# A change to a kernel

A Trainium2 kernel in raw Bass. Each change is traced through the code before it is run; then its result is given, and at the end why.

## The inputs

From the reference program:

~~~python
D_MODEL = 1024
BATCH = 1
SEQ = 256
DEPTH = 2
N_A_LAYERS = DEPTH // 2
N_B_LAYERS = DEPTH - N_A_LAYERS
POOL_WINDOWS = (2, 4, 8, 16)
N_POOL_GROUPS = len(POOL_WINDOWS)
POOL_GROUP = D_MODEL // N_POOL_GROUPS
HEAD_DIM = 128
N_HEADS = D_MODEL // HEAD_DIM
MOBA_BLOCK = 256
MOBA_TOPK = 3
Q_CHUNK = 64
D_FF = ((8 * D_MODEL // 3 + 255) // 256) * 256
ROPE_THETA = 10000.0
EPS = 1e-6
N_SUBLAYERS = 3
N_MOD = 3 * N_SUBLAYERS
MACARON_WEIGHT = 0.5
DEPTH_2 = 1
CHUNK = 64
Q_BLOCK = 128
SSM_WIDTH = 1024
SSM_GROUP = 16
SSM_GROUPS = SSM_WIDTH // SSM_GROUP
SSM_STATE = 64
DT_MIN = 1e-3
DT_MAX = 1e-1
MLA_HEADS = 16
QK_NOPE = 64
QK_ROPE = 32
V_HEAD = 64
Q_LORA = 256
KV_LORA = 256
MLA_WIDTH = MLA_HEADS * V_HEAD
ROPE_BASE = 10000.0
IN_SPLITS = (SSM_WIDTH, SSM_WIDTH, Q_LORA, KV_LORA, QK_ROPE, MLA_WIDTH, D_MODEL, D_MODEL)
IN_WIDTH = sum(IN_SPLITS)
_drawn_inputs = setup_inputs
def setup_inputs(seed=0):
    out = dict(first_inputs(seed))
    for name, value in second_inputs(seed + 1).items():
        if name != "x":
            out[name + "_2"] = value
    return out
def setup_inputs(seed=0):
    import zlib
    import numpy as np
    out = dict(_drawn_inputs(seed))
    spreads = {}
    factors = {'kv_norm': 5.585,
     'k_norm': 8.0,
     'q_norm': 8.0,
     'b_ada_2': 5.838,
     'g_pre_2': 8.0,
     'ssm_log_dt_2': 31.88,
     'ssm_a_re_2': 64.0,
     'ssm_a_im_2': 24.328,
     'ssm_b_re_2': 36.48,
     'ssm_b_im_2': 36.208,
     'ssm_c_re_2': 35.024,
     'ssm_c_im_2': 37.456,
     'b_glu_2': 64.0,
     'g_q_norm_2': 8.0,
     'g_kv_norm_2': 8.0,
     'g_post_2': 64.0}
    for name, (base, spread) in spreads.items():
        noise = np.random.default_rng([zlib.crc32(name.encode()), seed]).standard_normal(out[name].shape)
        drawn = base * np.exp(spread * noise) if base else spread * noise
        out[name] = __import__('jax').numpy.asarray(drawn.astype(out[name].dtype))
    for name, factor in factors.items():
        out[name] = (out[name] * factor).astype(out[name].dtype)
    return out
~~~

## The kernel

This version passes the check below. Parts that the changes do not touch are left out, as marked.

~~~python
from contextlib import ExitStack
import numpy as np
import concourse.bass as bass
from concourse import mybir
F32 = mybir.dt.float32
F32R = mybir.dt.float32r
I32 = mybir.dt.int32
ALU = mybir.AluOpType
ACT = mybir.ActivationFunctionType
AX = mybir.AxisListType.X
P = 128
D = 1024
KT = D // P
T = 256
FFN_TILES = 22
# ... lines 16 to 24 left out
UNIT, N_UNITS = {}, 0
for _name, _n in PHASES:
    UNIT[_name] = N_UNITS
# ... lines 28 to 36 left out
M_LAYER = [0, 88]
M_KV, M_2 = 72, 160
N_MOD = 184
# ... lines 40 to 46 stand in the diff
    OWNER += {"x": ["d", "a"], "y": ["a", "d"]}.get(_who, [_who] * 2) * (_n // 2) + [_who] * (_n % 2)
TILE_UNITS = {"pool": None, "qup": ("qup", 0, 2), "kvup": ("kvup", 0, 3)}
FINISHED, _parts = {}, 0
# ... lines 50 to 80 left out
NCH = T // STEP
CH = 8
LAGS = STEP + 1
OUT_AT = [1, 3, 6, 8, 11]
V_AT = {2: (0, 1, 2, 3), 5: (4, 5), 10: (6, 7)}
# ... lines 86 to 92 stand in the diff
    return TILE["att2+zm"] + 2 * g
LATE = (1, 2, 3)
LATE_STAGE = {1: 2, 2: 3, 3: 6}
def head_unit(f, n):
    return (UNIT["head2"] if f == 2 else FFN_BASE[f]) + n
def g_unit(f, j):
    return (head_unit(f, 0) if j < 2 else FFN_BASE[f]) + (2 * j if j < 2 else 3 * j - (2 if f in LATE else 1))
# ... lines 100 to 105 left out
def rows_before(stage):
    return KT * sum(n not in LATE_STAGE.values() for n in range(stage))
def build_program(nc, stream, gstream, c_rows_d, k_tab_d, vecs_d, cons_d, mask2_d, band_d, xin, pos_d, ssm_bw, ssm_bn, ssm_c, out):
    with ExitStack() as ctx:
        def sb(name, shape, dt=F32):
            return ctx.enter_context(nc.sbuf_tensor(name, shape, dt))
        def sem(name):
            return ctx.enter_context(nc.semaphore(name))
# ... lines 114 to 123 left out
        a_hi, a_lo = as_hi[:, :, 0:T], as_lo[:, :, 0:T]
# ... lines 125 to 133 left out
        coef = sb("coef", [P, 9, 32])
        mods = sb("mods", [P, N_MOD])
        eps_root = sb("eps_root", [P, 1])[:]
        att_s = sb("att_s", [P, 2, 16])
# ... lines 138 to 146 left out
        def region(kb, shape):
            return region_at(kb * 256, shape)
        rx = region(36, [T])
# ... lines 150 to 158 left out
        t_buf = region(56, [KT, T])
# ... lines 160 to 193 left out
            return gel_pairs[:, f // 2, 0, (f % 2) * T:(f % 2 + 1) * T]
        def gel_at(f):
            return gel_pairs[:, f // 2, 1, (f % 2) * T:(f % 2 + 1) * T]
# ... lines 197 to 209 stand in the diff
            return nc.dram_tensor(name, shape, F32, kind="Internal").ap()
        a_dram = scratch("a_dram", (32, 2 * P))
        w_dram = scratch("w_dram", (STEP - 1, KT, P, P))
# ... lines 213 to 218 stand in the diff
        used = sem("used")
        g_quarter = [[sem(f"g_quarter{i}{q}") for q in range(4)] for i in range(2)]
        g_done = sem("g_done")
# ... lines 222 to 226 left out
        c_in, mask_in, out_st = sem("c_in"), sem("mask_in"), sem("out_st")
        a_turned, a_copied, a_stored, a_in = sem("a_turned"), sem("a_copied"), sem("a_stored"), sem("a_in")
        bw_in, w_made, w_stored, ba_in = sem("bw_in"), sem("w_made"), sem("w_stored"), sem("ba_in")
        ca_done, bn_in, k_done, k_copied = sem("ca_done"), sem("bn_in"), sem("k_done"), sem("k_copied")
        k_made, k_stored, tt_clear, tt_in = sem("k_made"), sem("k_stored"), sem("tt_clear"), sem("tt_in")
        u_stored, u_in, gel_stored, gel_in = sem("u_stored"), sem("u_in"), sem("gel_stored"), sem("gel_in")
# ... lines 233 to 239 stand in the diff
        shift_cols, sq_pair, scaled_done, late_hh = sem("shift_cols"), sem("sq_pair"), sem("scaled_done"), sem("late_hh")
        shifts_out = sem("shifts_out")
        dve_s, act_s, pool_s = sem("dve_s"), sem("act_s"), sem("pool_s")
# ... lines 243 to 254 left out
        af_done, ah_done, al_done = sem("af_done"), sem("ah_done"), sem("al_done")
# ... lines 256 to 259 left out
        bu_done, bu_free, zz_done = sem("bu_done"), sem("bu_free"), sem("zz_done")
        y_done, gel_done, gv_done = sem("y_done"), sem("gel_done"), sem("gv_done")
        zm_done, glm_done = sem("zm_done"), sem("glm_done")
        zero_cols = sem("zero_cols")
        fin_done = sem("fin_done")
        done_sem = {"used": used, "part": part_done}
        def wait_tile(eng, o):
            which, n = FINISHED[o]
            eng.wait_ge(done_sem[which], n)
        def wait_freed(eng, o):
            who, n = freed_count(o)
            eng.wait_ge(freed[who], n)
        def vec(name, a=0, n=1):
            return vecs[:, VEC[name] + a:VEC[name] + a + n]
        def con(name, n):
            return cons[:, CON[name]:CON[name] + n]
        ident, ones = con("ident", P), con("ones", P)
        cos1, sin1 = con("cos1", T), con("sin1", T)
        STAGE = [(M_LAYER[0], 8 + M_LAYER[0], ("norm_g", 0)), (24, 32, ("norm_g", 8)), (48, 56, ("norm_g", 16)),
                 (88, 96, ("norm_g", 24)), (M_KV, M_KV + 8, ("kv_norm", 0)), (112, 120, ("norm_g", 32)),
                 (136, 144, ("norm_g", 40)), (M_2, M_2 + 8, ("g_pre", 0))]
        N_STAGES = len(STAGE)
# ... lines 282 to 285 left out
        def load_unit(sp, u, slot, i=0):
# ... lines 287 to 289 left out
        def split_hi(act, u, i=0):
            act.wait_ge(landed[u % LAND], i * (16 * 12 // LAND) + 16 * (u // LAND + 1))
            if u >= RING:
                act.wait_ge(used, i * 12 + (u - RING + 1))
            nc.scalar.copy(w_hi[:, u % RING], land[:, u % LAND]).then_inc(hi_done, 1)
        def split_lo(dve, u, i=0):
            dve.wait_ge(hi_done, i * 12 + (u + 1))
            nc.vector.tensor_tensor(w_lo[:, u % RING], land[:, u % LAND], w_hi[:, u % RING].bitcast(F32),
                                    ALU.subtract).then_inc(lo_done, 1)
        def products(pe, outs, pairs, start=True, stop=True, **kw):
            last = None
            for n, (lh, ll, rh, rl) in enumerate(pairs):
                first, end = start and n == 0, stop and n == len(pairs) - 1
                nc.tensor.matmul(outs, lh, rh, start=first, stop=False, **kw)
                nc.tensor.matmul(outs, lh, rl, start=False, stop=False, **kw)
                last = nc.tensor.matmul(outs, ll, rh, start=False, stop=end, **kw)
            return last
        def w_tile(u, a, n):
            return w_hi[:, u % RING, a:a + n], w_lo[:, u % RING, a:a + n]
        block = ctx.enter_context(nc.Block())
        @block.sync
        def _(sp):
# ... lines 312 to 318 left out
            def units(name, n):
# ... lines 320 to 397 left out
            sp.dma_start(con("mask", 3 * P), mask2_d).then_inc(mask_in, 16)
            units("lat", 4)
            units("kr", 1)
# ... lines 401 to 404 left out
            units("u", 6)
            units("qup", 4)
# ... lines 407 to 412 stand in the diff
            sp.wait_ge(tt_clear, 1)
            k_rows = k_dram.rearrange("f (j g p) m -> g p (f j) m", j=4, g=2)
# ... lines 415 to 439 left out
            for k in range(4):
# ... lines 441 to 443 left out
                sp.wait_ge(gel_done, 2 * k + 2)
# ... lines 445 to 450 left out
                load_unit(sp, u, u % LAND)
                u += 1
# ... lines 453 to 466 stand in the diff
                for k in range(KT):
                    pe.wait_ge(sq_done, KT * n + k + 1)
                    m = nc.tensor.matmul(nrm[:, 0:T], ones, t_buf[:, k], start=(k == 0), stop=(k == KT - 1))
                m.then_inc(nrm_done, 1)
            def keep_busy(n, rows=cos1, n_out=7):
                for _ in range(n):
                    nc.tensor.matmul(yT[n_out], ones, rows, start=True, stop=True)
            def column_unit(u, o, hi, lo, split_sem=None, before=0, n_out=P):
                wait_bank(pe, o)
                pe.wait_ge(lo_done, u + 1)
                for k in range(KT):
                    if split_sem is not None:
                        pe.wait_ge(split_sem, before + k + 1)
                    pair = (*w_tile(u, k * n_out, n_out), hi[:, k], lo[:, k])
                    m = products(pe, tiles[0:n_out, o % 2, 0:T], [pair], start=(k == 0), stop=(k == KT - 1))
                m.then_inc(used, 1)
            def first_units(u, outs, hi, lo, before, fresh=(0, 1, 2), paired=True, between=None):
# ... lines 484 to 488 left out
                pe.wait_ge(lo_done, u + (2 if paired else 1))
# ... lines 490 to 493 left out
                for c in range(2 if paired else 1, 3):
                    pe.wait_ge(lo_done, u + c + 1)
# ... lines 496 to 510 left out
            def late_columns(u, o, hi, lo, sem_, before, late=1):
                early = KT - late
                for c in range(2):
                    wait_bank(pe, o + c)
                    pe.wait_ge(lo_done, u + c + 1)
                    for k in range(early):
                        if c == 0:
                            pe.wait_ge(sem_, before + k + 1)
                        products(pe, tiles[:, (o + c) % 2, 0:T], [(*w_tile(u + c, k * P, P), hi[:, k], lo[:, k])],
                                 start=(k == 0), stop=False)
                for c in range(2):
                    for k in range(early, KT):
                        if c == 0:
                            pe.wait_ge(sem_, before + k + 1)
                        m = products(pe, tiles[:, (o + c) % 2, 0:T],
                                     [(*w_tile(u + c, k * P, P), hi[:, k], lo[:, k])], start=False, stop=(k == KT - 1))
                    m.then_inc(used, 1)
# ... lines 528 to 692 left out
            for part, bank_done in enumerate((v_bank, k_bank)):
                for k in range(KT):
# ... lines 695 to 698 left out
                    for tt in range(2):
                        rows = (x_hi[:, k, tt * P:(tt + 1) * P], x_lo[:, k, tt * P:(tt + 1) * P])
# ... lines 701 to 757 left out
            def o_rows(h):
# ... lines 759 to 768 left out
                m.then_inc(used, 1)
# ... lines 770 to 794 left out
            for h in range(3, HEADS_1):
# ... lines 796 to 798 left out
                o_rows(h - 3)
                values1(h)
            for h in range(HEADS_1 - 3, HEADS_1):
                o_rows(h)
# ... lines 803 to 809 stand in the diff
                    pe.wait_ge(ca_done, STEP)
                for jj in range(4):
                    for r in range(2):
                        m = nc.tensor.matmul(acc4[32 * jj:32 * jj + 32, 3, 64 * f:64 * f + 64], bn[:, r, 4 * f + jj],
# ... lines 814 to 817 left out
            for f in range(KT):
                lag_step(f)
# ... lines 820 to 825 stand in the diff
                for k in range(2):
                    pe.wait_ge(lsq_done, 2 * q + k + 1)
                    m = nc.tensor.matmul(nrm[:, q * T:(q + 1) * T], ones, lat_sq[:, 2 * q + k], start=(k == 0),
                                         stop=(k == 1))
            m.then_inc(lsum_done, 1)
            for n in range(2, 6):
                column_unit(UNIT["u"] + n, TILE["u"] + n, x_hi, x_lo)
            for n in range(4):
                u = UNIT["qup"] + n
                pe.wait_ge(lo_done, u + 1)
                if n == 0:
                    pe.wait_ge(al_done, 2)
                for pair in range(2):
# ... lines 839 to 844 left out
                    m.then_inc(used if pair else part_done, 1)
            def kvup_unit(n):
                u = UNIT["kvup"] + n
                pe.wait_ge(lo_done, u + 1)
                if n == 0:
                    pe.wait_ge(al_done, 4)
# ... lines 851 to 865 left out
                m.then_inc(used, 1)
            for n in range(3):
                kvup_unit(n)
            def beside(g):
                if g < 0:
                    for n in range(2):
                        column_unit(UNIT["u2"] + n, TILE["u2"] + n, x_hi, x_lo)
# ... lines 873 to 878 stand in the diff
            def state_in(f):
                if f == 0:
# ... lines 881 to 884 left out
                for jj in range(4):
                    for r in range(2):
                        for g in range(2):
                            rows, c = slice(64 * g, 64 * g + 64), r * T + jj * NCH
# ... lines 889 to 891 left out
            def state_out(f):
                if f == 0:
                    pe.wait_ge(tt_in, 16 * 2 * STEP)
                if f % 2 == 0:
                    pe.wait_ge(zz_done, f // 2 + 1)
                if f >= 2:
                    pe.wait_ge(gel_done, f - 1)
                z = ssm_z[(f // 2) % 2]
                for jj in range(4):
                    j, jz = 4 * f + jj, 4 * (f % 2) + jj
                    for g in range(2):
                        rows = slice(64 * g, 64 * g + 64)
# ... lines 904 to 918 left out
            late_columns(UNIT["glu"], TILE["glu"], a_hi, a_lo, al_done, 12, 2)
            for n in range(2, 16):
                column_unit(UNIT["glu"] + n, TILE["glu"] + n, a_hi, a_lo)
# ... lines 922 to 935 stand in the diff
            def link(ins):
                chain[0] += 1
                ins.then_inc(act_s, 1)
                act.wait_ge(act_s, chain[0])
# ... lines 940 to 942 left out
            def squares(n, ready, last_unit=None, beside=None):
                nc.scalar.activation(eps_root, con("eps", 1), ACT.Sqrt)
                for k in range(KT):
                    ready(k)
                    nc.scalar.square(t_buf[:, k], x[:, k]).then_inc(sq_done, 1)
                    if beside is not None and k < KT - 1:
                        split_hi(act, beside + k)
                act.wait_ge(nrm_done, n + 1)
                nc.scalar.activation(rx, nrm[:, 0:T], ACT.Sqrt, bias=con("eps", 1), scale=1.0 / D).then_inc(rt_done, 1)
# ... lines 952 to 958 left out
            def norm_hi_tile(stage, k, t, hi):
                act.wait_ge(t_done, rows_before(stage) + k + 1)
                nc.scalar.activation(hi[:, k], t[:, k], ACT.Identity,
                                     bias=coef[:, stage, 8 + k:9 + k]).then_inc(xh_done, 1)
            def late_rows(f, stage, n, ready, before=None, after=None):
                nc.scalar.activation(eps_root, con("eps", 1), ACT.Sqrt)
                for k in range(KT):
                    ready(k)
                    nc.scalar.activation(late_in[f][0][:, k, 0:T], x[:, k], ACT.Identity,
                                         scale=coef[:, stage, k:k + 1]).then_inc(xh_done, 1)
# ... lines 969 to 979 stand in the diff
                    nc.scalar.activation(eps_root, con("eps", 1), ACT.Silu)
            def late_shifts(f, j, i, per, a=0, n=2):
                act.wait_ge(used, i * 3 * per + ((u_unit(f, j) if a + n > 1 else g_unit(f, j)) + 1))
                b = 2 * (j % 2) + a
                nc.scalar.copy(shift_s[:, j % 2, a:a + n], quad[:, b:b + n, T]).then_inc(shifts_out, 1)
            def late_silu(f, j, i, per):
                act.wait_ge(shifts_out, i * per + ((FFN_TILES + 1) * LATE.index(f) + j + 1))
                act.wait_ge(scaled_done, i * per + (FFN_TILES * LATE.index(f) + j + 1))
                nc.scalar.activation(gate_up[:, j % 2, 0], gate_up[:, j % 2, 0], ACT.Silu,
                                     bias=shift_s[:, j % 2, 0:1]).then_inc(silu_done, 1)
            def late_hi(f, j, i, per):
                nd = OWNER[:TILE[f"ffn{f}"]].count("d")
                act.wait_ge(freed["d"], i * per + (nd + j + 1))
                act.wait_ge(used, i * 3 * per + (FFN_BASE[f] + 3 * j) if j or per else head_unit(f, 0))
                nc.scalar.copy(h_hi[:, j % 2], gate_up[:, j % 2, 1]).then_inc(late_hh, 1)
# ... lines 995 to 1029 left out
            def key_steps(part, m):
# ... lines 1031 to 1036 left out
                elif (part, m) == (1, 0):
                    nc.scalar.activation(q_r[:, 0], q_r[:, 0], ACT.Sqrt, bias=con("eps", 1),
                                         scale=1.0 / HEAD_DIM).then_inc(k_rooted, 1)
                elif part == 1 and m >= 2 or part == 2 and m < 2:
                    act.wait_ge(k_factor, 1)
                    n = 4 * (part - 1) + m - 2
                    for c, tt, head in cols[4 * n:4 * n + 4]:
                        nc.scalar.activation(k_raw[:, tt, head], k_raw[:, tt, head], ACT.Identity,
                                             scale=q_r[:, 0, c:c + 1]).then_inc(k_scaled, 1)
# ... lines 1046 to 1067 left out
            def evacuate(o, src, dst, func=ACT.Copy, **kw):
                wait_tile(act, o)
                nc.scalar.activation(dst, src, func, **kw).then_inc(freed["a"], 1)
            def tile_of(name, n):
                return tiles[:, (TILE[name] + n) % 2, 0:T]
            def exps(n, g, ws, scale):
                sm, pt = ws[g % 2]
                act.wait_ge(mx_done, n + 1)
                for h in range(2):
                    for qt, cols in SEEN:
                        r = 2 * qt + h
                        nc.scalar.activation(sm[:, h, cols], sm[:, h, cols], ACT.Exp, bias=att_s[:, g % 2, 4 + r:5 + r],
                                             scale=scale, accum_out=att_s[:, g % 2, 8 + r:9 + r]).then_inc(ex_done, 1)
# ... lines 1081 to 1153 left out
            def q_root(half):
                act.wait_ge(q_sums, half + 1)
                c = 3 * P + 8 * half
                nc.scalar.activation(q_r[:, 0, 8 * half:8 * half + 8], nrm[:, c:c + 8], ACT.Sqrt, bias=con("eps", 1),
                                     scale=1.0 / HEAD_DIM).then_inc(q_roots, 1)
            def exp_head(h):
                act.wait_ge(shift1, h + 1)
                for qt, cols in ((0, slice(0, P)), (1, slice(P, 3 * P))):
                    nc.scalar.activation(sm1[:, h % 4, cols], sm1[:, h % 4, cols], ACT.Exp,
                                         bias=att1_s[:, 1, h % 2, qt:qt + 1], scale=q_r[:, 1, 2 * h + qt:2 * h + qt + 1],
                                         accum_out=att1_s[:, 2, h % 2, qt:qt + 1]).then_inc(exp1, 1)
# ... lines 1165 to 1204 left out
            squares(6, lambda k: act.wait_ge(x_upd, 4 * KT + k + 1), UNIT["lat"] + 3)
            norm_hi(7)
            act.wait_ge(k_done, 1)
            nc.scalar.copy(ksb.rearrange("p f m -> p (f m)"), acc4[:, 3]).then_inc(k_copied, 1)
            next_unit = [UNIT["lat"] + 4]
            def ahead(n=1):
                for _ in range(n):
                    if next_unit[0] < N_UNITS:
                        split_hi(act, next_unit[0])
                        next_unit[0] += 1
            for n in range(4):
                evacuate(TILE["lat"] + n, third if n == 2 else tile_of("lat", n), lat_raw[:, n])
                ahead()
                wait_freed(act, TILE["lat"] + n)
                nc.scalar.square(lat_sq[:, n], lat_raw[:, n]).then_inc(lsq_done, 1)
            wait_tile(act, TILE["kr"])
            nc.scalar.copy(kr_buf[64:96, 0], tile_of("kr", 0)[64:96])
            nc.scalar.copy(kr_buf[64:96, 1], tile_of("kr", 0)[96:P]).then_inc(freed["a"], 1)
            ahead()
            def u_evacuate(name, n, f):
# ... lines 1225 to 1236 stand in the diff
                        nc.scalar.copy(a_hi[:, k], lat_n[:, k]).then_inc(ah_done, 1)
            for n in range(4):
                ahead()
# ... lines 1240 to 1305 left out
            for n in range(KT):
                if n >= 2:
                    act.wait_ge(gv_done, n - 1)
                evacuate(TILE["glu"] + 2 * n, tile_of("glu", 2 * n), sig_t[:, n % 2], ACT.Sigmoid,
                         bias=vec("b_glu", 8 + n))
                if n < KT - 1:
                    ahead(2)
                if n >= 1:
                    act.wait_ge(gv_done, n)
                    nc.scalar.copy(x_hi[:, n - 1], gel_at(n - 1)).then_inc(xh_done, 1)
            act.wait_ge(gv_done, KT)
            nc.scalar.copy(x_hi[:, 7], gel_at(7)).then_inc(xh_done, 1)
            ahead(2)
            nc.scalar.activation(eps_root, con("eps", 1), ACT.Sqrt)
            for n in range(KT):
# ... lines 1321 to 1333 stand in the diff
            blocks = [G_PRE]
            V = nc.vector
            def link(ins):
                chain[0] += 1
                ins.then_inc(dve_s, 1)
                dve.wait_ge(dve_s, chain[0])
            def g_part(b, q, vector, i=0):
                rows = g_land[:, b % 2, q]
                dve.wait_ge(g_quarter[b % 2][q], i * 16 + 16 * (b // 2 + 1))
                V.scalar_tensor_tensor(out=rows, in0=rows, scalar=1.0, in1=c_rows[vector], op0=ALU.mult, op1=ALU.mult,
                                       accum_out=mods[:, bass.ds(i * 8 + (4 * b + q), 1)]).then_inc(g_done, 1)
# ... lines 1345 to 1347 left out
            def hidden(f, j, i, per):
# ... lines 1349 to 1354 left out
                if j >= 2 or per:
                    dve.wait_ge(used, i * 12 + (FFN_BASE[f] + 3 * (j - 2) + 4 + 1))
# ... lines 1357 to 1371 left out
            def late_hidden(f, j, i, per):
                nd = OWNER[:TILE[f"ffn{f}"]].count("d")
                dve.wait_ge(silu_done, i * per + (FFN_TILES * f + j + 1))
                V.scalar_tensor_tensor(out=gate_up[:, j % 2, 1], in0=gate_up[:, j % 2, 1],
                                       scalar=shift_s[:, j % 2, 1:2], in1=gate_up[:, j % 2, 0],
                                       op0=ALU.add, op1=ALU.mult).then_inc(freed["d"], 1)
# ... lines 1378 to 1388 left out
            def late_rows(f, stage, n):
                hi, lo = late_in[f]
                for k in range(KT):
                    dve.wait_ge(xh_done, KT * stage + k + 1)
                    V.scalar_tensor_tensor(out=lo[:, k, 0:T], in0=x[:, k], scalar=coef[:, stage, k:k + 1],
                                           in1=hi[:, k, 0:T].bitcast(F32), op0=ALU.mult,
                                           op1=ALU.subtract).then_inc(xl_done, 1)
                for k in range(0, KT, 2):
# ... lines 1397 to 1405 stand in the diff
                if isinstance(weight, float):
                    link(V.tensor_scalar(coef[:, stage, 16:24], coef[:, stage, 24:32], 1.0, weight, ALU.add, ALU.mult))
                else:
                    link(V.scalar_tensor_tensor(out=coef[:, stage, 16:24], in0=coef[:, stage, 24:32], scalar=1.0,
                                                in1=weight, op0=ALU.add, op1=ALU.mult))
            def norm_coef(stage):
                sh, sc, (gname, g0) = STAGE[stage]
                dve.wait_ge(g_done, 4 * blocks[0])
                link(V.tensor_tensor(coef[:, stage, 24:32], mods[:, sc:sc + 8], vec("bias", sc, 8), ALU.add))
                link(V.scalar_tensor_tensor(out=coef[:, stage, 0:8], in0=coef[:, stage, 24:32], scalar=1.0,
                                            in1=vec(gname, g0, 8), op0=ALU.add, op1=ALU.mult))
                V.tensor_tensor(coef[:, stage, 8:16], mods[:, sh:sh + 8], vec("bias", sh, 8),
                                ALU.add).then_inc(coef_done, 1)
                dve.wait_ge(coef_done, stage + 1)
            def root(n):
                dve.wait_ge(rt_done, n + 1)
                link(V.reciprocal(rx, rx))
# ... lines 1423 to 1427 left out
            def norm_tile(stage, k, t, factor=rx):
                V.scalar_tensor_tensor(out=t[:, k], in0=x[:, k], scalar=coef[:, stage, k:k + 1], in1=factor,
                                       op0=ALU.mult, op1=ALU.mult).then_inc(t_done, 1)
            def norm_lo(stage, k, t, hi, lo):
                n = stage
                dve.wait_ge(xh_done, KT * n + k + 1)
                dve.wait_ge(t_done, rows_before(stage) + k + 1)
                V.scalar_tensor_tensor(out=lo[:, k], in0=t[:, k], scalar=coef[:, stage, 8 + k:9 + k],
                                       in1=hi[:, k].bitcast(F32), op0=ALU.add, op1=ALU.subtract).then_inc(xl_done, 1)
            def update(k, src, stage, signal):
                V.scalar_tensor_tensor(out=x[:, k], in0=src, scalar=coef[:, stage, 16 + k:17 + k], in1=x[:, k],
                                       op0=ALU.mult, op1=ALU.add).then_inc(signal, 1)
# ... lines 1440 to 1454 left out
            def out_part(n):
# ... lines 1456 to 1741 left out
            for k in range(KT):
                if k < KT - 2:
                    dve.wait_ge(y_bank, 9 + k // 2 + 1)
                else:
                    dve.wait_ge(used, UNIT["o"] + HEADS_1)
# ... lines 1747 to 1751 left out
            def ahead(n=1):
                for _ in range(n):
                    if next_unit[0] < N_UNITS:
                        split_lo(dve, next_unit[0])
                        next_unit[0] += 1
            def a_part(k, src, ah, signal):
                dve.wait_ge(ah_done, ah)
                V.tensor_tensor(a_lo[:, k], src, a_hi[:, k].bitcast(F32), ALU.subtract).then_inc(signal, 1)
# ... lines 1760 to 1762 left out
            ahead(3)
            dve.wait_ge(k_copied, 1)
            for f in range(KT):
                m = V.scalar_tensor_tensor(out=ksb[:, f, 0:16], in0=con("eye16", 16), scalar=vec("ssm_d", f),
                                           in1=ksb[:, f, 0:16], op0=ALU.mult, op1=ALU.add)
            m.then_inc(k_made, 1)
# ... lines 1769 to 1775 stand in the diff
                    ahead()
                if n == 2:
                    dve.wait_ge(lrt_done, 1)
                    for q, (name, k0) in enumerate((("g_q", 0), ("g_kv", 2))):
                        half = rh[:, q * T:(q + 1) * T]
                        link(V.reciprocal(half, half))
                        for k in range(2):
                            V.scalar_tensor_tensor(out=lat_n[:, k0 + k], in0=lat_raw[:, k0 + k], scalar=vec(name, k),
                                                   in1=half, op0=ALU.mult, op1=ALU.mult).then_inc(af_done, 1)
# ... lines 1785 to 1788 left out
                if n == 4:
# ... lines 1790 to 1793 left out
                    V.tensor_tensor(kr_buf[96:P, 0], rope_t[R, 0, 0], rope_t[R, 0, 1], ALU.add).then_inc(kr_done, 1)
            def q2_turn(g):
                o = TILE["qup"] + g
                wait_tile(dve, o)
                V.tensor_tensor(q2[:, 2 * g:2 * g + 2], tiles[:, o % 2].rearrange("p (h t) -> p h t", h=2),
                                q_tab.unsqueeze(1).to_broadcast([P, 2, T]), ALU.mult).then_inc(freed["d"], 1)
# ... lines 1800 to 1830 left out
            def ssm_part(n):
# ... lines 1832 to 1854 left out
                else:
                    rows = lambda t: t.rearrange("p (j c) -> p j c", c=NCH)[:, :, 0:NCH - 1]
# ... lines 1857 to 1872 left out
            for i, (nm, n) in enumerate(GATES):
# ... lines 1874 to 1877 left out
                if nm == "glm":
                    wait_freed(dve, TILE["glm"] + n)
# ... lines 1880 to 1886 left out
            for n in range(KT):
                wait_tile(dve, TILE["glu"] + 2 * n + 1)
                wait_freed(dve, TILE["glu"] + 2 * n)
                V.scalar_tensor_tensor(out=gel_at(n), in0=tiles[:, (TILE["glu"] + 2 * n + 1) % 2, 0:T],
                                       scalar=vec("b_glu", n), in1=sig_t[:, n % 2], op0=ALU.add,
                                       op1=ALU.mult).then_inc(freed["d"], 1)
                wait_freed(dve, TILE["glu"] + 2 * n + 1)
# ... lines 1894 to 1896 left out
                for k in range(max(n - 1, 0), n if n < KT - 1 else KT):
                    dve.wait_ge(xh_done, KT * N_STAGES + k + 1)
                    V.tensor_tensor(x_lo[:, k], gel_at(k), x_hi[:, k].bitcast(F32), ALU.subtract).then_inc(xl_done, 1)
            ahead(2)
            for n in range(KT):
                wait_tile(dve, TILE["brs"] + n)
                V.tensor_tensor(gel_at(n), tiles[:, (TILE["brs"] + n) % 2, 0:T], gs_t[:, n],
                                ALU.mult).then_inc(freed["d"], 1)
                wait_freed(dve, TILE["brs"] + n)
                V.tensor_tensor(mrg[:, n], mrg[:, n], gel_at(n), ALU.add).then_inc(af_done, 1)
                if n < KT - 1:
                    ahead()
                if n:
# ... lines 1910 to 1926 stand in the diff
            G = nc.gpsimd
            def link(ins):
                chain[0] += 1
                ins.then_inc(pool_s, 1)
                pool.wait_ge(pool_s, chain[0])
            def cmul(out_, a, b, tmp, last=None):
# ... lines 1933 to 1941 left out
                else:
                    m.then_inc(last, 1)
# ... lines 1944 to 2041 left out
def columns(w):
    k, n = w.shape
    return w.reshape(k // P, P, n // P, P).transpose(2, 1, 0, 3).reshape(n // P, P, -1)
def turned(w):
    return np.concatenate([w, w[..., -16:], w[..., -32:-16]], axis=-1)
def ffn_units(f, w_in, w_out):
    gate_up, rows = columns(w_in), w_out.reshape(FFN_TILES, P, D)
# ... lines 2049 to 2057 left out
def constants():
# ... lines 2059 to 2078 left out
    rows, t = np.arange(P)[:, None], np.arange(T)[None, :]
# ... lines 2080 to 2091 left out
def kernel(**inp):
# ... lines 2093 to 2097 left out
    parts = [
# ... lines 2099 to 2108 left out
        a["w_kv_up_2"][0].reshape(2, P, 4, 512).transpose(2, 1, 0, 3).reshape(4, P, -1),
        columns(w_in2[:, 768:1024]),
        columns(w_in2[:, 2592:3616]),
        columns(w_in2[:, 1024:2048]),
        columns(a["w_br_mla_2"][0]),
        columns(w_in2[:, 4640:5664]),
# ... lines 2115 to 2121 stand in the diff
    gstream = np.concatenate([blocks(a["ada_w"][0]), blocks(a["kv_ada_w"]), blocks(a["ada_w"][1]),
                              blocks(a["w_ada_2"][0])])
    bias = np.concatenate([a["ada_b"][0], a["kv_ada_b"], a["ada_b"][1], a["b_ada_2"][0]])
    states = lambda v: v.reshape(32, P).T
# ... lines 2126 to 2148 left out
    arrays = {
        "stream": stream, "gstream": gstream, "c_rows": np.concatenate([a["c"], a["c_2"]]),
        "k_tab": k_tab, "vecs": vecs, "cons": cons, "mask2": mask2, "band": band,
        "x_t": a["x"][0].T.reshape(KT, P, T).transpose(1, 0, 2),
        "pos": np.tile(a["positions_2"], (64, 1)).astype(np.int32), "ssm_bw": ssm_bw,
        "ssm_bn": ssm_bn, "ssm_c": ssm_c,
    }
    arrays = {name: np.ascontiguousarray(v) for name, v in arrays.items()}
# ... lines 2157 to 2163 stand in the diff
~~~

## The check

Each version is built for the chip and then run in the instruction-level simulator with its race detector on. The run must end, and the outputs must be finite and agree with the reference within bounds. A version can fail by a data race, a semaphore race, a deadlock, NaN or inf, wrong values, a read of memory that it has not written, or a refusal by the build. The simulator fills memory that was never written with NaN and refuses most reads of bytes that still belong to an earlier tile.

## Change 1, to the kernel above

~~~diff
--- before.py
+++ after.py
@@ -40,7 +40,7 @@
 TILES = [("ffn0", 22, "d"), ("pool", 8, "d"), ("ffn1", 22, "d"), ("ffn2", 22, "d"),
          ("ffn3", 22, "d"), ("lat", 4, "a"), ("kr", 1, "a"),
          ("u", 6, "a"), ("qup", 8, "d"), ("kvup", 12, "a"), ("u2", 2, "a"), ("att2+zm", 16, "x"), ("zs", 8, "a"),
-         ("brm", 8, "a"), ("glm", 8, "a"), ("gls", 8, "a"), ("glu", 16, "y"), ("brs", 8, "d"), ("out", 8, "a")]
+         ("brm", 8, "a"), ("glm", 8, "a"), ("gls", 8, "a"), ("glu", 16, "y"), ("brs", 8, "d")]
 TILE, OWNER = {}, []
 for _name, _n, _who in TILES:
     TILE[_name] = len(OWNER)
@@ -86,7 +86,6 @@
 Y_AT = [8, 14, 20, 26]
 HI_AT = {19: (0, 1, 2, 3), 26: (4, 5)}
 GATES = [(_name, _n) for _name in ("zs", "brm", "glm", "gls") for _n in range(KT)]
-LAST = [(0, 4), (4, 6), (6, 8)]
 def zm_tile(n):
     return TILE["att2+zm"] + 2 * n + 1
 def att2_tile(g):
@@ -197,13 +196,15 @@
         zs_t = region(40, [KT, T])
         mrg = region(48, [KT, T])
         gs_t = region(16, [KT, T])
-        o_raw = region(8, [KT, T])
+        o_rows, post_row = region(8, [2, D]), region(56, [D])
+        out_sums, out_part, out_root = att_s[:, 0, 0:4], att_s[:, 1, 0:2], att_s[:, 1, 2:4]
         acc4 = ctx.enter_context(nc.psum_tensor("acc4", [P, 4, 512], F32))
         quad = ctx.enter_context(nc.psum_tensor("quad", [P, 4, 512], F32))
         tiles, nrm, av_bank = quad[:, 0:2], quad[:, 2], quad[:, 3]
         yT = [acc4[:, n // 2, (n % 2) * T:(n % 2 + 1) * T] for n in range(KT)]
         y_out = [nrm, av_bank]
         third = acc4[:, 0, 0:T]
+        x_turned = [av_bank, acc4[:, 1], acc4[:, 2], acc4[:, 0]]
         late_sum = acc4[:, 3, 0:T]
         qacc = [acc4[:, h % 4, (h // 4) * T:(h // 4 + 1) * T] for h in range(HEADS_1)]
         def scratch(name, shape):
@@ -213,6 +214,7 @@
         u_dram = scratch("u_dram", (KT, P, T))
         k_dram = scratch("k_dram", (KT, P, STEP * 16))
         g_dram = scratch("g_dram", (KT, P, T))
+        post_dram = scratch("post_dram", (P, KT))
         landed = [sem(f"landed{i}") for i in range(LAND)]
         hi_done = sem("hi_done")
         lo_done = sem("lo_done")
@@ -233,7 +235,9 @@
         freed = {"d": sem("freed_d"), "a": sem("freed_a")}
         part_done = sem("part_done")
         x_upd = sem("x_upd")
-        sq_sum = sem("sq_sum")
+        x_turn, x_home = sem("x_turn"), sem("x_home")
+        post_made, post_stored, post_in = sem("post_made"), sem("post_stored"), sem("post_in")
+        out_bank, out_rooted, out_weighed = sem("out_bank"), sem("out_rooted"), sem("out_weighed")
         sq_done, nrm_done, rt_done = sem("sq_done"), sem("nrm_done"), sem("rt_done")
         t_done, xh_done, xl_done = sem("t_done"), sem("xh_done"), sem("xl_done")
         silu_done, hh_done, h_done = sem("silu_done"), sem("hh_done"), sem("h_done")
@@ -407,6 +411,8 @@
             sp.wait_ge(k_made, 1)
             sp.dma_start(k_dram.rearrange("f c m -> c f m"), ksb).then_inc(k_stored, 16)
             units("kvup", 4)
+            sp.wait_ge(post_made, 1)
+            sp.dma_start(post_dram, coef[:, 8, 0:8]).then_inc(post_stored, 16)
             units("u2", 2)
             units("zm", 4)
             sp.wait_ge(k_stored, 16)
@@ -453,14 +459,23 @@
                 sp.wait_ge(gel_stored, 128 * (k + 1))
                 sp.dma_start(gel_pairs[:, k, 1].rearrange("p (f t) -> p f t", f=2),
                              g_dram[2 * k:2 * k + 2].rearrange("f c t -> c f t")).then_inc(gel_in, 16)
+            sp.wait_ge(zz_done, 4)
+            sp.wait_ge(post_stored, 16)
+            sp.dma_start(post_row, post_dram.rearrange("c k -> (c k)").unsqueeze(0).to_broadcast([P, D])).then_inc(post_in, 16)
             for u in range(u, N_UNITS):
                 load_unit(sp, u, u % LAND)
-            for n, (a, b) in enumerate(LAST):
-                sp.wait_ge(fin_done, n + 1)
-                sp.dma_start(out[:, a:b], x[:, a:b]).then_inc(out_st, 16)
-            sp.wait_ge(out_st, 16 * len(LAST))
+            for b in range(4):
+                half = slice((b % 2) * 512, (b % 2 + 1) * 512)
+                sp.wait_ge(fin_done, b + 1)
+                sp.dma_start(out[:, b // 2, half], o_rows[:, b // 2, half]).then_inc(out_st, 16)
+            sp.wait_ge(out_st, 16 * 4)
         @block.tensor
         def _(pe):
+            def turn_rows(k):
+                for tt in range(2):
+                    c = (2 * (k % 2) + tt) * P
+                    m = nc.tensor.transpose(x_turned[k // 2][:, c:c + P], x[:, k, tt * P:(tt + 1) * P], ident)
+                m.then_inc(x_turn, 1)
             def sum_squares(n):
                 if n:
                     pe.wait_ge(rt_done, n)
@@ -803,7 +818,8 @@
             late_head(3, 6)
             ffn_late(3)
             sum_squares(6)
-            keep_busy(3)
+            for k in (0, 1, 2, 3, 4, 5, 7):
+                turn_rows(k)
             def lag_step(f):
                 if f == 0:
                     pe.wait_ge(bn_in, 16)
@@ -820,6 +836,8 @@
             first_columns(UNIT["lat"], TILE["lat"], KT * 7)
             column_unit(UNIT["lat"] + 3, TILE["lat"] + 3, x_hi, x_lo)
             column_unit(UNIT["kr"], TILE["kr"], x_hi, x_lo)
+            wait_freed(pe, TILE["lat"] + 2)
+            turn_rows(6)
             for n in range(2):
                 column_unit(UNIT["u"] + n, TILE["u"] + n, x_hi, x_lo)
             for q in range(2):
@@ -873,6 +891,7 @@
                 else:
                     column_unit(UNIT["zm"] + g, zm_tile(g), x_hi, x_lo)
             pe.wait_ge(k_copied, 1)
+            pe.wait_ge(x_home, 4)
             attention(0, 8, att2_tile, q2, k2, v2, P, V_2, ws2, lambda g: (
                 wait_freed(pe, TILE["qup"] + g), pe.wait_ge(kb_done, 1), wait_freed(pe, TILE["kvup"] + (11 if g > 1 else 2))), beside,
                       lambda: kvup_unit(3))
@@ -922,14 +941,24 @@
             late_columns(UNIT["brs"], TILE["brs"], x_hi, x_lo, xl_done, KT * N_STAGES)
             for n in range(2, KT):
                 column_unit(UNIT["brs"] + n, TILE["brs"] + n, x_hi, x_lo)
-            late_columns(UNIT["out"], TILE["out"], a_hi, a_lo, al_done, 20)
-            for n in range(2, KT):
-                column_unit(UNIT["out"] + n, TILE["out"] + n, a_hi, a_lo)
-            pe.wait_ge(rt_done, 7)
-            pe.wait_ge(sq_sum, KT - 2)
-            nc.tensor.matmul(nrm[:, 0:T], ones, t_buf[:, 0], start=True, stop=False)
-            pe.wait_ge(sq_done, KT * 8)
-            nc.tensor.matmul(nrm[:, 0:T], ones, t_buf[:, KT - 1], start=False, stop=True).then_inc(nrm_done, 1)
+            def out_rows(units, tt, c, last=False):
+                rows = []
+                for n in units:
+                    u, k = UNIT["out"] + n, slice(tt * P, (tt + 1) * P)
+                    rows.append((a_hi[:, n, k], a_lo[:, n, k], *w_tile(u, c * 512, 512)))
+                return products(pe, acc4[:, 2 * tt + c], rows, start=units[0] == 0, stop=last)
+            for n in range(KT - 2):
+                pe.wait_ge(lo_done, UNIT["out"] + n + 1)
+                pe.wait_ge(al_done, 20 + n + 1)
+                for tt in range(2):
+                    for c in range(2):
+                        m = out_rows([n], tt, c)
+                m.then_inc(used, 1)
+            pe.wait_ge(lo_done, UNIT["out"] + KT)
+            pe.wait_ge(al_done, 20 + KT)
+            for tt in range(2):
+                for c in range(2):
+                    out_rows([KT - 2, KT - 1], tt, c, last=True).then_inc(out_bank, 1)
         @block.scalar
         def _(act):
             chain = [0]
@@ -969,11 +998,11 @@
                 for k in range(KT):
                     nc.scalar.square(t_buf[:, k], x[:, k]).then_inc(sq_done, 1)
                 split_hi(act, head_unit(f, 3))
-                split_hi(act, head_unit(f, 4))
                 if before is not None:
                     before()
                 act.wait_ge(nrm_done, n + 1)
                 nc.scalar.activation(rx_late, late_sum, ACT.Sqrt, bias=con("eps", 1), scale=1.0 / D).then_inc(rt_done, 1)
+                split_hi(act, head_unit(f, 4))
                 if after is not None:
                     after()
                 else:
@@ -1225,12 +1254,17 @@
                 evacuate(TILE[name] + n, tile_of(name, n).rearrange("p (c t) -> p t c", t=STEP),
                          uT[:, f].rearrange("p (t c) -> p t c", t=STEP))
                 ahead()
+            def row_home(n):
+                act.wait_ge(x_turn, 8 if n == 3 else 2 * n + 2)
+                nc.scalar.copy(x[:, 2 * n:2 * n + 2].rearrange("p k t -> p (k t)"), x_turned[n]).then_inc(x_home, 1)
             for n in range(6):
                 u_evacuate("u", n, n)
                 if n == 1:
                     act.wait_ge(lsum_done, 1)
                     nc.scalar.activation(rh[:], nrm[:], ACT.Sqrt, bias=con("eps", 1),
                                          scale=1.0 / 256).then_inc(lrt_done, 1)
+                if n < 4:
+                    row_home(n)
                 if n in (2, 3):
                     for k in (2 * n - 4, 2 * n - 3):
                         act.wait_ge(af_done, k + 1)
@@ -1321,13 +1355,19 @@
                 ahead()
                 act.wait_ge(af_done, 12 + n + 1)
                 nc.scalar.copy(a_hi[:, n], mrg[:, n]).then_inc(ah_done, 1)
-            for n in range(KT):
-                wait_tile(act, TILE["out"] + n)
-                nc.scalar.square(t_buf[:, n], tile_of("out", n)).then_inc(sq_done, 1)
-                evacuate(TILE["out"] + n, tile_of("out", n), o_raw[:, n], ACT.Identity, scale=coef[:, 8, n:n + 1])
-                ahead()
-            act.wait_ge(nrm_done, 8)
-            nc.scalar.activation(rx, nrm[:, 0:T], ACT.Sqrt, bias=con("eps", 1), scale=1.0 / D).then_inc(rt_done, 1)
+            ahead(KT)
+            for tt in range(2):
+                for c in range(2):
+                    b = 2 * tt + c
+                    act.wait_ge(out_bank, b + 1)
+                    link(nc.scalar.activation(t_buf[:, 2 * b:2 * b + 2].rearrange("p k t -> p (k t)"), acc4[:, b], ACT.Square,
+                                              accum_out=out_sums[:, b:b + 1]))
+                    if c == 0:
+                        link(nc.scalar.activation(out_part[:, tt:tt + 1], out_sums[:, b:b + 1], ACT.Identity,
+                                                  bias=con("eps", 1), scale=1.0 / D))
+                    else:
+                        nc.scalar.activation(out_root[:, tt:tt + 1], out_sums[:, b:b + 1], ACT.Sqrt,
+                                             bias=out_part[:, tt:tt + 1], scale=1.0 / D).then_inc(out_rooted, 1)
         @block.vector
         def _(dve):
             chain = [0]
@@ -1397,9 +1437,9 @@
                     dve.wait_ge(sq_done, KT * n + k + 2)
                     V.tensor_tensor(t_buf[:, k], t_buf[:, k], t_buf[:, k + 1], ALU.add).then_inc(sq_pair, 1)
                 split_lo(dve, head_unit(f, 3))
-                split_lo(dve, head_unit(f, 4))
                 dve.wait_ge(rt_done, n + 1)
                 link(V.reciprocal(rx_late, rx_late))
+                split_lo(dve, head_unit(f, 4))
             def gate_coef(stage, col, weight):
                 dve.wait_ge(g_done, 4 * blocks[0])
                 link(V.tensor_tensor(coef[:, stage, 24:32], mods[:, col:col + 8], vec("bias", col, 8), ALU.add))
@@ -1769,7 +1809,7 @@
             ahead(2)
             dve.wait_ge(g_done, 4 * N_G)
             link(V.tensor_tensor(coef[:, 8, 24:32], mods[:, 176:184], vec("bias", 176, 8), ALU.add))
-            link(V.tensor_tensor(coef[:, 8, 0:8], coef[:, 8, 24:32], vec("g_post", 0, 8), ALU.mult))
+            V.tensor_tensor(coef[:, 8, 0:8], coef[:, 8, 24:32], vec("g_post", 0, 8), ALU.mult).then_inc(post_made, 1)
             R = slice(64, 96)
             for n in range(6):
                 if n != 2:
@@ -1910,17 +1950,36 @@
                     a_part(n - 1, mrg[:, n - 1], 28 + n, al_done)
             a_part(7, mrg[:, 7], 36, al_done)
             ahead(KT + 1)
-            dve.wait_ge(sq_done, KT * 7 + 1)
-            for n in range(1, KT - 1):
-                dve.wait_ge(sq_done, KT * 7 + n + 1)
-                V.tensor_tensor(t_buf[:, 0], t_buf[:, 0], t_buf[:, n], ALU.add).then_inc(sq_sum, 1)
-                dve.wait_ge(sq_sum, n)
-            root(7)
-            for n, (a, b) in enumerate(LAST):
-                V.tensor_tensor(o_raw[:, a:b], o_raw[:, a:b], rx.unsqueeze(1).to_broadcast([P, b - a, T]),
-                                ALU.mult).then_inc(t_done, 1)
-                dve.wait_ge(t_done, rows_before(N_STAGES) + n + 1)
-                V.tensor_tensor(x[:, a:b], x[:, a:b], o_raw[:, a:b], ALU.add).then_inc(fin_done, 1)
+            def bank_rows(b):
+                return o_rows[:, b // 2, (b % 2) * 512:(b % 2 + 1) * 512]
+            def out_weigh(b):
+                dve.wait_ge(out_bank, b + 1)
+                k0 = 4 * (b % 2)
+                V.tensor_tensor(bank_rows(b).rearrange("p (k c) -> p k c", k=4),
+                                acc4[:, b].rearrange("p (k c) -> p k c", k=4),
+                                post_row.rearrange("p (c k) -> p k c", k=KT)[:, k0:k0 + 4], ALU.mult).then_inc(out_weighed, 1)
+            def out_factor(tt):
+                dve.wait_ge(out_rooted, tt + 1)
+                link(V.reciprocal(out_root[:, tt:tt + 1], out_root[:, tt:tt + 1]))
+            def out_finish(b):
+                tt, c = divmod(b, 2)
+                rows = bank_rows(b).rearrange("p (k t) -> p k t", k=4)
+                dve.wait_ge(out_weighed, b + 1)
+                V.scalar_tensor_tensor(out=rows, in0=rows, scalar=out_root[:, tt:tt + 1],
+                                       in1=x[:, 4 * c:4 * c + 4, tt * P:(tt + 1) * P],
+                                       op0=ALU.mult, op1=ALU.add).then_inc(fin_done, 1)
+            dve.wait_ge(x_home, 4)
+            dve.wait_ge(post_in, 16)
+            out_weigh(0)
+            out_weigh(1)
+            out_factor(0)
+            out_finish(0)
+            out_weigh(2)
+            out_finish(1)
+            out_weigh(3)
+            out_factor(1)
+            out_finish(2)
+            out_finish(3)
         @block.gpsimd
         def _(pool):
             chain = [0]
@@ -2115,7 +2174,7 @@
         columns(w_in2[:, 3616:4640]),
         columns(a["w_glu_2"][0]).reshape(2, KT, P, WIDTH)[::-1].transpose(1, 0, 2, 3).reshape(16, P, WIDTH),
         columns(a["w_br_ssm_2"][0]),
-        columns(a["w_out_2"][0]),
+        a["w_out_2"][0].reshape(KT, P, D),
     ]
     stream = np.concatenate(parts)
     blocks = lambda w: w.reshape(D, -1, 4, P).transpose(1, 3, 2, 0)
@@ -2157,7 +2216,7 @@
     nc = bacc.Bacc("TRN2", target_bir_lowering=False, num_devices=1)
     args = [nc.dram_tensor(f"in_{name}", v.shape, mybir.dt.from_np(v.dtype), kind="ExternalInput").ap()
             for name, v in arrays.items()]
-    out = nc.dram_tensor("out_t", (P, KT, T), F32, kind="ExternalOutput").ap()
+    out = nc.dram_tensor("out_t", (P, 2, D), F32, kind="ExternalOutput").ap()
     build_program(nc, *args, out)
     r = run_bass_kernel_spmd(nc, [{f"in_{name}": v for name, v in arrays.items()}], core_ids=[0])
-    return r.results[0]["out_t"].transpose(1, 0, 2).reshape(D, T).T.reshape(1, T, D)
+    return r.results[0]["out_t"].transpose(1, 0, 2).reshape(1, T, D)
~~~

### Trace

1. The hunks, in order:
   - TILES drops "out", and LAST goes.
   - o_raw becomes `o_rows` at region(8, [2, D]), and `post_row` is added at region(56, [D]). out_sums, out_part and out_root are views of att_s. `x_turned` names PSUM banks.
   - post_dram is added. sq_sum is replaced by x_turn, x_home, post_made, post_stored, post_in, out_bank, out_rooted and out_weighed.
   - sync: stores coef[:, 8, 0:8], broadcasts it into post_row, and makes four output DMAs.
   - tensor: `turn_rows`, a wait on x_home, and an out product with activations stationary, into acc4 banks 0-3.
   - scalar: `row_home`, and squares of acc4 with accumulators. One split_hi is moved.
   - vector: one split_lo moved, post_made, and out_weigh/out_factor/out_finish.
   - host: w_out in row order, and the output in (P, 2, D).

2. Moved splits. Does moving `split_hi(act, head_unit(f, 4))` behind the nrm_done wait form a cycle? nrm_done comes from PE's sum of squares, which rests on sq_done and sq_pair. The DVE mirror sits after `rt_done`, which ACT signals before its own moved split. DVE's split waits hi_done, which ACT gives right after rt_done. Both keep unit order. The printed lines show no cycle; some of PE's late body is left out.

3. turn_rows. The PE order is k = 0,1,2,3,4,5,7, then 6. For k=0, columns 0 and 128 of av_bank; for k=1, columns 256 and 384. k=7 writes acc4 bank 0 at columns 256-511. `third = acc4[:, 0, 0:T]` holds lat tile 2 in columns 0-255. Could that matmul's start flag destroy k=7's columns? By the Trainium skill's PSUM page, first_mm clears bits, not data, so the finished transposes stay. `wait_freed(pe, TILE["lat"] + 2)` holds k=6 until ACT has read tile 2. Transpose operands are x and ident, both F32 in SBUF, with PSUM output: legal.

4. row_home. It waits for x_turn at 2, 4, 6, 8 for n = 0, 1, 2, 3. The increments cover {0,1}, {2,3}, {4,5}, {7,6}, so each threshold covers its pair. PE signals x_turn 8 before the u columns, so ACT at u tile 3 cannot starve PE. The write into x comes after u tile 0, whose products needed every x_lo tile of stage 7, hence every DVE read of x. ACT's own squares are older still. `pe.wait_ge(x_home, 4)` precedes attention's reuse of banks. This closes.

5. Row layout. After row_home, x[:, k, tt*128 + c] holds x at token tt*128+p, channel k*128+c. out_finish(b) takes x[:, 4c:4c+4, tt*P:(tt+1)*P], shape [P,4,128], against rows [P,4,128]. For b=3, tt=1 and c=1: channels 512-1023 of tokens 128-255. Host transposition of (P,2,D) by (1,0,2) gives token order tt*128+p. Values agree.

6. Weights by channel. coef[p, 8, k] is stored to post_dram (P, KT), so flat index c*8+k. post_row is read as "(c k) -> k c", k0 = 4*(b%2). For b=1 it reads k = 4..7, c = 0..127, flat offsets 4..1023. The order is right, and each out_weigh spans nearly the whole 4 KiB row of post_row.

7. Out products. Stationary a_hi[:, n, tt half] is 128 columns and moving w_tile is 512, one full bank; b = 2*tt + c. The first six units accumulate with start only at unit 0. The last call has units 6 and 7, `last=True`, and increments out_bank once per bank: values 1, 2, 3, 4 in order. Units 6 and 7 no longer raise used; the last split waits for N_UNITS - RING, which the earlier increments meet if RING is at least 2. No final wait on "out" tiles remains in the printed code.

8. Small factors. out_sums b is accumulated and linked. out_part[tt] = sum/1024 + eps is linked before the Sqrt reads it as bias. out_root is att_s[:, 1, 2:4], disjoint from out_part at 0:2. DVE waits out_rooted tt+1. These orders hold.

9. Scratch of the squares. Which bytes does ACT overwrite? `t_buf = region(56, [KT, T])`: with region_at(kb * 256), tile k is 256 floats at 56+k KiB, so it covers 56-64 KiB. `post_row` is region(56, [D]), 1024 floats at 56-60 KiB, i.e. t_buf tiles 0..3. The square for b=0 writes t_buf[:, 0:2], 56-58 KiB, the lower half of post_row. For b=1 it writes t_buf[:, 2:4], 58-60 KiB, the upper half. b=2 and b=3 write 60-64 KiB, clear of it.

10. Does anything order those writes after the reads? ACT for b=0 waits only `out_bank` >= 1. DVE `out_weigh(0)` waits `out_bank` >= 1 plus x_home and post_in, long satisfied. out_weighed is incremented by DVE but awaited only by DVE in out_finish; ACT never waits for it. Semaphores free both engines from the same matmul, one writing 56-58 KiB and the other reading it. out_weigh(1), (2) and (3) also read the row, later still, possibly after it holds squares. Even if DVE's first read won, out_weigh(2) follows out_finish(0), which needs ACT's root of tt=0, which follows the squares of b=0 and b=1: those reads certainly see squares. So the values are wrong too, and the first accesses are unordered.

11. PSUM at the same point. ACT's Square reads acc4[:, b] and DVE's out_weigh(b) reads acc4[:, b], both released by out_bank b+1. The Trainium skill's PSUM page says that two engines on one bank and quadrant at once collide, reads against reads included. For b=0 nothing separates the two engines; this is a second fault of the same class.

12. Remaining: post_row is loaded after zz_done 4 and post_stored 16, and read after post_in 16; o_rows is written whole by out_weigh before out_finish. Other tenants of those bytes are in left-out lines. The four stores wait fin_done 1..4 in DVE's order 0,1,2,3, and that closes.

13. Weighing: the run should reach the out stage, where ACT's write to t_buf[:, 0:2] and DVE's read of post_row share bytes with no semaphore between them, on every schedule. The race detector should meet this before any comparison of the outputs, where later weighings would be wrong as well. A data race is expected first.

Verdict before the run: it fails with a data race (chance of passing: 4 in 100).

### Result

The version failed with a data race.

~~~text
PsumBankConflict: PSUM bank conflict (core 0): Activation READ(acc4) and the earlier DVE READ(acc4) both use PSUM bank 0, partitions 0-31, and nothing orders them: the earlier instruction is DVE instruction #1477 and engine Activation is only synchronized with DVE instructions through #1476.
Prior Instruction I-16949 : DVE TensorTensor wait:S[out_bank]>=1 out=[dt.float32@arena_set+2048:[[23936, 128], [1, 512]]] in=[dt.float32@acc4_set:[[2048, 128], [1, 512]], dt.float32@arena_set+14336:[[23936, 128], [1, 4], [8, 128]]] op=AluOpType.mult  update:S[out_weighed]++1
Current Instruction I-13987 : ACT Activation wait:S[out_bank]>=1 out=[dt.float32@arena_set+14336:[[23936, 128], [1, 512]], dt.float32@att_s_set:[[32, 128], [1, 1]]] in=[dt.float32@acc4_set:[[2048, 128], [1, 512]], 0, 1, 0] func=ActivationFunctionType.Square  update:S[act_s]++1
~~~

## Trying a fix

Step 11 found it: bank 0 is `acc4[:, 0]`, DVE #1477 is `out_weigh(0)`, and Activation, synchronized only through #1476, runs the first Square. ACT needs `out_weighed`. Steps 9 and 10 found the scratch overlap at +14336, 56 KiB, which needs other tiles.

~~~diff
--- before.py
+++ after.py
@@ -1361,5 +1361,7 @@
                     b = 2 * tt + c
                     act.wait_ge(out_bank, b + 1)
-                    link(nc.scalar.activation(t_buf[:, 2 * b:2 * b + 2].rearrange("p k t -> p (k t)"), acc4[:, b], ACT.Square,
+                    act.wait_ge(out_weighed, b + 1)
+                    s = 4 + 2 * (b % 2)
+                    link(nc.scalar.activation(t_buf[:, s:s + 2].rearrange("p k t -> p (k t)"), acc4[:, b], ACT.Square,
                                               accum_out=out_sums[:, b:b + 1]))
                     if c == 0:
~~~

Each Square now follows the weighing of its bank, and its scratch stays in 60-64 KiB, clear of `post_row`. Scratch reuse is ordered by `link`. `out_factor(0)` comes after `out_weigh(1)`, and `out_factor(1)` after `out_weigh(3)`, so the new waits form no cycle. The remaining risk is a wrong value or another tenant in left-out lines, since the run had not reached the later weighings or the stores. Chance of passing: 85 in 100.

The patched version passed the check.

The pass confirms that the bank conflict is gone and the outputs agree in the simulator; the patched version was not run on a chip. The patch cures both slips: `out_weighed` orders the reads of each bank, and tiles 4 to 7 keep squares off `post_row`. No run tested the scratch move alone. The kept `out_bank` wait is already implied by `out_weighed`.

## Why change 1 failed

The Trainium skill's PSUM page decides it: ScalarE and VectorE on one bank and quadrant need an order, even for two reads. Before the change ACT alone read the "out" tiles, for square and evacuation, and DVE worked on SBUF copies. On a chip, the page measured `PSUM_COLLISION` and wrong data for such overlapping reads; the overwritten weights would be wrong on any hardware.

The trace in hindsight. The forecast of a data race was right, and step 11 decided it; steps 9 and 10 found the overlap of `post_row` and `t_buf`. Step 13 put the SBUF overlap first and step 11 called the bank conflict second, but the detector reported the bank conflict, on the same two instructions. Steps 2, 7 (RING) and 12 rested partly on left-out lines. The patched version leaves the turned rows, the moved splits, the out products, `o_rows` and the place of `post_row` as they were, so its pass settles those doubts for the simulator, step 12's doubt about other tenants included.

To carry over. Any two of TensorE, ScalarE and VectorE that touch the same PSUM bank and quadrant need an order, even if both only read; when one matmul semaphore releases two engines there, look for a chain of waits from one to the other. When a new buffer is placed by region offset, compare its bytes with every scratch written while it is still needed.
